# A change to a kernel

A Trainium2 kernel in raw Bass. Each change is traced through the code before it is run; then its result is given, and at the end why.

## The inputs

From the reference program:

~~~python
D_MODEL = 1024
BATCH = 1
SEQ = 256
DEPTH = 2
CTX_LEN = 256
GRID_W = 64
EPS = 1e-6
A_HEADS = 4
A_QK = 128
A_V = 256
A_WIDTH = A_HEADS * A_V
A_CHUNK = 64
F_BIAS_LO = 3.0
F_BIAS_HI = 6.0
B_HEADS = 8
B_QK = 64
B_V = 128
B_WIDTH = B_HEADS * B_V
B_QBLOCK = 128
ROPE_AXIS_DIM = B_QK // 2
ROPE_THETA = 10000.0
C_GROUPS = 4
C_GROUP_DIM = 256
C_WIDTH = C_GROUPS * C_GROUP_DIM
N_BRANCH = 3
COL_SIZES = (
    A_HEADS * A_QK, A_HEADS * A_QK, A_WIDTH, 4 * A_HEADS, A_WIDTH, A_WIDTH,
    B_HEADS * 2 * B_QK, B_HEADS * 2 * B_QK, B_WIDTH, B_WIDTH,
    C_WIDTH, C_WIDTH,
    N_BRANCH * D_MODEL,
)
D_IN = 2 * A_HEADS * A_QK + 3 * A_WIDTH + 4 * A_HEADS + 4 * B_HEADS * B_QK + 2 * B_WIDTH + 2 * C_WIDTH + N_BRANCH * D_MODEL
HEAD_DIM = 64
MEM_LEN = 256
Q_BLOCK = 128
NEG = -1e30
A_HEADS_2 = 8
A_KV_HEADS = 2
B_KV_HEADS = 2
B_WINDOW = 128
C_HEADS = 8
C_Q_RANK = 256
C_KV_RANK = 128
C_NOPE = 64
C_ROPE = 32
C_V = 64
D_HEADS = 8
D_WIN_R = 8
D_WIN_C = 16
X_HEADS = 4
def setup_inputs(seed=0):
    out = dict(first_inputs(seed))
    for name, value in second_inputs(seed + 1).items():
        if name != "x":
            out[name + "_2"] = value
    return out
def setup_inputs(seed=0):
    import zlib
    import numpy as np
    out = dict(_drawn_inputs(seed))
    spreads = {}
    factors = {'norm_w': 7.103,
     'a_norm_w': 8.0,
     'q_norm_w': 8.0,
     'k_norm_w': 8.0,
     'lambda_q1': 6.69,
     'lambda_k1': 5.162,
     'lambda_q2': 5.05,
     'lambda_k2': 6.487,
     'subln_w': 8.0,
     'g_mix_2': 3.146,
     'g_qa_2': 8.0,
     'g_ka_2': 8.0,
     'sink_b_2': 64.0,
     'g_cq_2': 8.0,
     'g_ckv_2': 8.0,
     'rpb_d_2': 4.803,
     'g_xq_2': 7.324,
     'g_mem_2': 4.435,
     'g_ffn_2': 3.16}
    for name, (base, spread) in spreads.items():
        noise = np.random.default_rng([zlib.crc32(name.encode()), seed]).standard_normal(out[name].shape)
        drawn = base * np.exp(spread * noise) if base else spread * noise
        out[name] = jnp.asarray(drawn.astype(out[name].dtype))
    for name, factor in factors.items():
        out[name] = (out[name] * factor).astype(out[name].dtype)
    return out
~~~

## The kernel

This version passes the check below. Parts that the changes do not touch are left out, as marked.

~~~python
import math
from contextlib import ExitStack
import numpy as np
import concourse.bass as bass
from concourse import mybir
F32 = mybir.dt.float32
F32R = mybir.dt.float32r
I32 = mybir.dt.int32
ALU = mybir.AluOpType
ACT = mybir.ActivationFunctionType
AX = mybir.AxisListType.X
EPS = 1e-6
# ... lines 13 to 22 left out
def plan_units():
    us = []
    def add(tag, parts, k0=0, kn=8, kind="conv"):
        us.append((tag, kind, k0, kn, parts))
# ... lines 27 to 39 left out
    def merge(br, base):
        mg = lambda j: ("w_in", l, r(base + 128 * j, base + 128 * j + 128))
        wx = lambda j: (f"w_{br}_out", l, r(128 * j, 128 * j + 128))
        for j in range(8):
            add("m_" + br, [mg(0), mg(1)] if j == 0 else [wx(j - 1), mg(j + 1) if j < 7 else wx(7)])
            if (q := ada_at(l, br, j)) is not None:
# ... lines 46 to 92 left out
    for l in range(2):
# ... lines 94 to 103 left out
        else:
# ... lines 105 to 112 left out
            add("uq", [("w_uq_2", 0, r(0, 768))], kn=2)
            add("ukv", [("w_ukv_2", 0, r(0, 1024))], kn=1)
# ... lines 115 to 118 left out
        for j in range(2):
            add("x_o", [("w_xo_2", l, r(512 * j, 512 * j + 512))], kn=4)
# ... lines 121 to 123 left out
        for j in range(8):
            add("dn", [("w_down_2", l, r(128 * j, 128 * j + 128))], k0=0, kn=11)
            add("dn", [("w_down_2", l, r(128 * j, 128 * j + 128))], k0=11, kn=11)
# ... lines 127 to 143 left out
    def mark(self, *events, by=1):
        self.n += by
        for event in events:
            self.at[event] = self.n
        return self.sem, by
# ... lines 149 to 154 left out
    def wait_ge(self, signal, *events):
        if not self.real:
            return
        v = max(signal.at[event] for event in events)
        if self.seen.get(signal.name, 0) < v:
            self.seen[signal.name] = v
            self.x.wait_ge(signal.sem, v)
    def wait_own(self, signal):
        if self.real and signal.n and self.seen.get(signal.name, 0) < signal.n:
            self.seen[signal.name] = signal.n
            self.x.wait_ge(signal.sem, signal.n)
def program(nc, wpk, xin, memt, vec, tabs, tabs2, rpb, out):
# ... lines 167 to 176 left out
    words = [kn * sum(len(p[2]) for p in parts) for _, _, _, kn, parts in units]
    ctx = ExitStack()
    with ctx:
# ... lines 180 to 183 left out
        PS = ctx.enter_context(nc.psum_tensor("PS", [128, 8, 512], F32))
        X = sb("X", [128, 8, 512])
        HY = sb("HY", [128, 2, 8192], F32R)
# ... lines 187 to 205 left out
        pe_step = signal("pe_step")
        hi_split = signal("hi_split")
        act_step = signal("act_step")
        lo_split = signal("lo_split")
        dve_step = signal("dve_step")
        pool_step = signal("pool_step")
# ... lines 212 to 238 left out
        def bank(b):
            return PS[:, b]
        def v2(b):
            return bank(b).rearrange("p (a c) -> p a c", a=2)
        def hy(base, kn, n):
            parts = HY[:, :, base:base + kn * n].rearrange("p s (k t) -> p s k t", k=kn)
            return parts[:, 0], parts[:, 1], parts
# ... lines 246 to 252 left out
        def unit_view(buf, u):
            kn = units[u][3]
            return buf[:, 0:words[u]].rearrange("p (k c) -> p k c", k=kn)
# ... lines 256 to 282 left out
        Y2, _, GA, GB = (hy(2048 * i, 8, 256) for i in range(4))
# ... lines 284 to 399 left out
        kraw, sqk = tm(4608, [2, 256]), tm(1536, [256])
        kr, cw, kw = tm(1536, [1, 256]), tm(0, [2, 256]), tm(512, [1, 256])
        csq, ksq = tm(1024, [2, 256]), tm(768, [1, 256])
        QD, KD, VD, QC, KC, VC_ = tm(7168, [4, 256]), tm(8192, [4, 256]), tm(9216, [2, 512]), tm(2560, [8, 256]), tm(5120, [8, 256]), tm(0, [2, 8, 64])
        def g_of(j):
            return tm(5120 + 512 * (j % 4), [2, 256])
        gu_free = 2
        def gu_banks(j):
            b = (2, 4, 0)[j % 3]
            return PS[:, b:b + 2]
        def dn_bank(j):
            return (0, 2)[j % 2]
        low_sums = [tm(1536 * i, [2, 256]) for i in range(2)]
        def x_keys(l, h):
            return xk[:, h] if l == 0 else X[:, h, 0:256]
        def x_values(l, h, kb):
            return xv[:, kb, 128 * h:128 * h + 128] if l == 0 else X[:, 4 + 2 * kb + h // 2, 128 * (h % 2):128 * (h % 2) + 128]
        def s_bank(stage, h):
            return (2, 3, 6, 7)[h % 4]
        def y_bank(stage, h):
            if stage[0] == "x":
                return bank(h)
            return bank(h // 2 % 2)
        def outputs_of(stage, p):
            return (2 * p, 2 * p + 1) if stage[0] == "x" else (p,)
# ... lines 425 to 430 stand in the diff
        def head_rc(h, qt):
            return colS[:, 8 * (h % 4) + 6 + qt:8 * (h % 4) + 7 + qt]
        pair_rc = [tm(4608 + 256 * i, [2, 128]) for i in range(2)]
        def pair_roots(p):
            c = 16 * (p % 2)
            return colS[:, c:c + 16].rearrange("p (h e) -> p e h", h=2)[:, 6:8]
        ident_r, window_r = HY[:, 0, 2048:2176], HY[:, 0, 2176:2432].rearrange("p (q k) -> p q k", q=2)
        window = winm.rearrange("p q k -> p (q k)")[:, 128:384]
        nsink = small[:, 40:48]
        def sink_pair(h):
            c = 8 * (h % 4)
            return colS[:, c:c + 16].rearrange("p (a b) -> p a b", a=2)[:, :, 0:2]
        def stage_of(l):
            return (("ab", "cd")[l], 0)
        def out_bank(l, j, h):
            return h + 2 * (j % 2) if l else h
        def value_bank(j):
            return 0 if j == 2 else 2 + j % 2
        def c_gate(l, g, c):
            return c_z[:, c, 256 * (g % 2):256 * (g % 2) + 256] if l else c_z[:, c]
        def tensor_program(P):
            free = {}
            def mm(o, l, r, start=True, stop=True):
                return P.x.matmul(o, l, r, start=start, stop=stop)
            def turned(o, i):
# ... lines 456 to 468 left out
            def proj_t(o, u, c0, m, hl, ready, k0, kn, t0, n, *events, start=True, stop=True):
                w, v = weights(u)
                for k in range(kn):
                    split_done(u, k)
                    if ready:
                        P.wait_ge(*ready(k0 + k))
                    t = mm3(o, w[:, k, c0:c0 + m], v[:, k, c0:c0 + m], hl[0][:, k0 + k, t0:t0 + n],
                            hl[1][:, k0 + k, t0:t0 + n], start and k == 0, stop and k == kn - 1)
                t.then_inc(*projected.mark(*events))
            def proj_halves(o, u, c0, hl, ready, k0, kn, *events, start=True, stop=True):
                w, v = weights(u)
                for k in range(kn):
# ... lines 481 to 483 left out
                    t = mm(o[:, 0:256], v[:, k, c0:c0 + 128], hl[0][:, k0 + k], False, stop and k == kn - 1)
                t.then_inc(*projected.mark(*events))
            def proj_k(o, u, hl, ready, kn, tt0, *events):
                w, v = weights(u)
                for k in range(kn):
# ... lines 489 to 491 left out
                    t = mm3(o, hl[0][:, k, tt0:tt0 + 128], hl[1][:, k, tt0:tt0 + 128], w[:, k, 0:256], v[:, k, 0:256],
                            k == 0, k == kn - 1)
# ... lines 494 to 581 left out
            def branch_a(l):
# ... lines 583 to 604 left out
                def queries(h):
                    u = place["a_qk", 4 * l + h]
                    P.wait_ge(dve_step, ("a_z", l, h - 1, 0))
                    proj_t(bank(0)[:, 0:N], u, 0, 128, H, ready, 0, 8, t0, N, ("a_q", l, h))
                def keys(h):
                    u = place["a_qk", 4 * l + h]
                    P.wait_ge(dve_step, ("a_z", l, h - 1, 1))
                    proj_t(bank(1), u, 128, 128, H, ready, 0, 8, 0, 512, ("a_k", l, h), ("unit", u))
# ... lines 613 to 637 left out
                def o_gate(h):
                    u = place["a_o", 4 * l + h]
                    for c in range(2):
                        P.wait_ge(act_step, ("a_v", l, h, c))
                        proj_t(bank(c)[:, 0:N], u, 128 * c, 128, H, ready, 0, 8, t0, N, ("a_o", l, h, c), *([("unit", u)] if c else []))
# ... lines 643 to 664 left out
                for h in range(4):
# ... lines 666 to 682 left out
                    for c in range(2):
                        P.wait_ge(act_step, ("a_o", l, h, c))
                        proj_t(bank(c)[:, 0:N], u, 128 * c, 128, H, ready, 0, 8, t0, N, ("a_z", l, h, c), *([("unit", u)] if c else []))
# ... lines 686 to 715 left out
            def merge(l, br, last):
                t0, N = lay(l)
                def gate(u, c, j, *events):
# ... lines 719 to 724 left out
                    proj_t(bank(j % 2)[:, 0:N], u, c, 128, H, h_ready(l), 0, 8, t0, N, ("m_gate", l, br, j), *events)
                def value(u, c, j, *events):
# ... lines 727 to 733 left out
                    proj_t(bank(2 + j % 2)[:, 0:N], u, c, 128, YB, lambda k: ((dve_step if br == "a" else pool_step), ("YB", l, br, k)), 0, 8, t0, N,
                           ("m_value", l, br, j), *events)
                for j in range(8):
# ... lines 737 to 760 left out
                    if (q := ada_at(l, br, j)) is not None:
# ... lines 762 to 764 left out
            def merge_b(l):
                t0, N = lay(l)
                base = B_BASE[l]
                def modulation(j):
                    if (q := ada_at(l, "b", j)) is not None and q < 22:
# ... lines 770 to 790 left out
                for j in range(8):
# ... lines 792 to 799 left out
                    proj_t(bank(j % 2)[:, 0:N], u, 128 * (j % 2), 128, H, h_ready(l), 0, 8, t0, N, ("m_gate", l, "b", j),
# ... lines 801 to 856 left out
            def branch_b(l):
# ... lines 858 to 875 left out
                for n in range(B_BASE[l]):
# ... lines 877 to 879 left out
                    if (a := B_QK[l].get(n % B_PER[l])) is not None:
                        for c, x in enumerate("qk"):
                            P.wait_ge(pool_step, ("b_ready", l, p, x, 1))
# ... lines 883 to 909 left out
            def branch_c(l):
# ... lines 911 to 913 left out
                P.wait_ge(pool_step, "half")
# ... lines 915 to 927 left out
                for g in range(4):
# ... lines 929 to 937 left out
                    for c in range(2):
# ... lines 939 to 944 left out
                        proj_t(bank(c)[:, 0:N], u, 128 * c, 128, H, ready, 0, 8, t0, N, ("c_z", l, g, c), *([("unit", u)] if c else []))
# ... lines 946 to 959 left out
            def project_out(l):
# ... lines 961 to 978 left out
                for j in range(4):
                    u = place["w_out", 4 * l + j]
                    for h in range(2):
# ... lines 982 to 984 left out
                        else:
                            proj_t(bank(out_bank(l, j, h))[:, 0:N], u, 128 * h, 128, H, merged_ready, 0, 8, t0, N,
# ... lines 987 to 1010 left out
                return lambda k: (dve_step, (name, k))
            def mem(k):
                return dve_step, ("mem_low", k)
            def two(u, b, hl, ready, event):
                for c in range(2):
                    proj_t(bank(b)[:, 256 * c:256 * c + 256], u, 128 * c, 128, hl, ready, 0, 8, 0, 256, event, *([("unit", u)] if c else []))
            def by_steps(b, u, c0, hl, ready, kn, *events):
                w, v = weights(u)
                for k in range(kn):
                    split_done(u, k)
                    P.wait_ge(*ready(k))
                    for c in range(2):
                        at = c0 + 128 * c
                        t = mm3(bank(b)[:, 256 * c:256 * c + 256], w[:, k, at:at + 128], v[:, k, at:at + 128], hl[0][:, k, 0:256], hl[1][:, k, 0:256],
                                k == 0 and c == 0, k == kn - 1 and c == 1)
                t.then_inc(*projected.mark(*events))
            def twok(u, b, hl, ready, event):
                for i in range(2):
                    proj_k(bank(b)[:, 256 * i:256 * i + 256], u, hl, ready, 8, 128 * i, event, *([("unit", u)] if i else []))
            def resid(stage, tag, n_units, kn, cols, first_free):
                l = stage[1]
                for j in range(n_units):
                    u = place[tag, j + (n_units * l if tag == "x_o" else 0)]
                    for i in range(cols // 256):
                        b = i % 2 if cols > 256 else j % 2
# ... lines 1036 to 1045 stand in the diff
                    if stage[0] == "ab" and s == 4:
                        P.wait_ge(act_step, "window")
                    for h in (2 * s, 2 * s + 1):
                        need(h)
                        P.wait_ge(*freed(stage, h - 4)) if s >= 2 else first_s(h)
                    banded = stage[0] == "ab" and s >= 4
                    for qt in range(2):
                        for h in (2 * s, 2 * s + 1):
                            t = mm(v2(s_bank(stage, h))[:, qt], qf(h, qt), kf(h), qt == 0 or not banded, not banded)
                            if qt and not banded:
                                t.then_inc(*pe_step.mark((stage, "s", h)))
                    if banded:
                        for h in (2 * s, 2 * s + 1):
                            for qt in range(2):
                                o = 128 * (1 - qt)
                                t = mm(v2(s_bank(stage, h))[:, qt, o:o + 128], ident_r, window_r[:, qt], False, qt == 1)
                            t.then_inc(*pe_step.mark((stage, "s", h)))
                def denominators(p):
                    for h in (2 * p, 2 * p + 1):
                        if stage[0] == "x":
                            P.wait_ge(dve_step, (stage, "rc", h))
                        ofree(h)
                    if stage[0] == "x":
                        for h in (2 * p, 2 * p + 1):
                            for qt in range(2):
                                t = turned(y_bank(stage, h)[:, 256 + 128 * qt:384 + 128 * qt], head_rc(h, qt).to_broadcast([128, 128]))
                            t.then_inc(*pe_step.mark((stage, "den", h)))
                        return
                    P.wait_ge(pool_step, (stage, "rc_wide", p))
                    for qt in range(2):
                        t = turned(y_bank(stage, 2 * p)[:, 256 + 128 * qt:384 + 128 * qt], pair_rc[p % 2][:, qt])
                    t.then_inc(*pe_step.mark((stage, "den", 2 * p), (stage, "den", 2 * p + 1)))
                def values(p):
                    for h in (2 * p, 2 * p + 1):
                        P.wait_ge(act_step, (stage, "wt", h))
                    for kb in range(2):
                        for h in (2 * p, 2 * p + 1):
                            t = mm(ofun(h), vf(h, kb), SMT[:, h % 2, kb], kb == 0, kb == 1)
                            if kb:
                                t.then_inc(*pe_step.mark((stage, "pv", h)))
# ... lines 1086 to 1094 left out
                if stage[0] == "x":
# ... lines 1096 to 1100 left out
                    denominators(0)
                    values(0)
                    turns(1)
                    denominators(1)
# ... lines 1105 to 1107 left out
                for s in range(n_heads // 2 + 2):
# ... lines 1109 to 1112 left out
                    if s + 1 < n_heads // 2:
                        scores(s + 1)
                    if s >= 2:
                        denominators(s - 2)
                        values(s - 2)
                    if 1 <= s <= n_heads // 2:
                        turns(s - 1)
            def memory(i, half, b):
                tag, j = ("x_k", "x_v")[i // 2], i % 2
                u = place[tag, j]
                if tag == "x_k":
                    proj_t(bank(b)[:, 256 * half:256 * half + 256], u, 128 * half, 128, M2, mem, 0, 8, 0, 256, (tag, 0, j),
# ... lines 1125 to 1133 left out
            def self_attention():
# ... lines 1135 to 1146 left out
                for i in range(4):
# ... lines 1148 to 1155 left out
                    for c in range(2):
                        proj_t(bank(j)[:, 256 * c:256 * c + 256], u, 128 * c, 128, GA, hm, 0, 8, 0, 256, ("ab_q", i),
# ... lines 1158 to 1197 left out
                def ofun(h):
                    return y_bank(("ab", 0), h)[64 * (h % 2):64 * (h % 2) + 64, 0:256]
# ... lines 1200 to 1210 left out
            def latent_attention():
# ... lines 1212 to 1214 left out
                by_steps(0, u, 0, GB, hm, 8, "cq", ("unit", u))
# ... lines 1216 to 1218 left out
                proj_t(bank(1)[:, 0:256], u, 0, 128, GB, hm, 0, 8, 0, 256, "ckv")
# ... lines 1220 to 1255 left out
                for h in range(8):
                    b = h // 2 % 2
                    P.wait_ge(act_step, ("qc", h // 2 - 2) if h >= 4 else ("d_v", b))
                    proj_t(bank(b)[0:96, 256 * (h % 2):256 * (h % 2) + 256], u, 96 * h, 96, CQ, None, 0, 2, 0, 256, ("qc", h // 2),
# ... lines 1260 to 1267 left out
                for h in range(8):
# ... lines 1269 to 1273 left out
                    proj_t(bank(b)[0:64, 256 * (h % 2):256 * (h % 2) + 256], u, 128 * h, 64, CKV, None, 0, 1, 0, 256, ("kc", h // 2))
# ... lines 1275 to 1289 left out
                def ofun(h):
                    return y_bank(("cd", 0), h)[64 * (h % 2):64 * (h % 2) + 64, 0:256]
# ... lines 1292 to 1303 left out
            def second_block(l):
# ... lines 1305 to 1319 left out
                def last_queries(c):
                    u = place["x_q", 2 * l + 1]
                    P.wait_ge(dve_step, (stage_of(l), "x", 3))
                    proj_t(bank(1)[:, 256 * c:256 * c + 256], u, 128 * c, 128, GA, normed(f"gxq{l}"), 0, 8, 0, 256, ("xq", l, 1),
# ... lines 1324 to 1363 left out
                for j in range(8):
                    for i in range(2):
# ... lines 1366 to 1368 left out
                        proj_halves(bank(dn_bank(j)), u, 0, MID, lambda k: (pool_step, ("mid", l, k)), 11 * i, 11,
                                    ("dn", l, j, i), ("unit", u), start=i == 0, stop=i == 1)
            P.wait_ge(consts_in, "first")
            P.wait_ge(pool_step, "constants")
# ... lines 1373 to 1416 left out
        def scalar_program(A):
            def act(o, i, f, *events, **kw):
                return A.x.activation(o, i, f, **kw).then_inc(*act_step.mark(*events))
            def convert(u):
                if u is None:
# ... lines 1422 to 1424 left out
                if (before := unit_before(u)) is not None:
# ... lines 1426 to 1437 left out
            def high(u, part):
                n, c, s, r = words[u], cut_of(u), slot(u), ring_slot(u)
                a, z = (0, c) if part == 0 else (c, n)
                A.wait_ge(raw_in[r], u)
                A.x.activation(wh[:, s, a:z], raw[:, r, a:z], ACT.Copy).then_inc(*hi_split.mark((u, part)))
# ... lines 1443 to 1464 left out
            def branch_a(l):
# ... lines 1466 to 1482 left out
                if l:
                    A.wait_ge(pool_step, ("m_sum", l - 1, "c", 7))
# ... lines 1485 to 1603 left out
            def merge(l, br, last):
                t0, N = lay(l)
                def gate(j):
                    A.wait_ge(projected, ("m_gate", l, br, j))
                    if j >= 3:
                        if br == "a":
                            A.wait_ge(dve_step, ("m_value", l, br, j - 3))
                        else:
                            A.wait_ge(pool_step, ("m_sum", l, br, j - 3))
# ... lines 1613 to 1616 left out
                def merged(ks):
                    for k in ks:
                        A.wait_ge(projected, ("m_gate", l, br, 7))
                        A.wait_ge(pool_step, ("m_sum", l, br, k))
# ... lines 1621 to 1656 left out
            def slot_b(l, n, chunk=None):
# ... lines 1658 to 1671 left out
                if chunk is not None:
# ... lines 1673 to 1715 left out
            def branch_b(l):
                t0, N = lay(l)
                for n in range(B_BASE[l]):
                    slot_b(l, n, n - 1 if n else None)
                    if (a := B_QK[l].get(n % B_PER[l])) is not None:
# ... lines 1721 to 1731 left out
            def branch_c(l):
# ... lines 1733 to 1741 left out
                def gated(g):
                    A.wait_ge(pool_step, ("c_y", l, g, 1))
# ... lines 1744 to 1749 left out
                for g in range(4):
                    for b in seqs:
# ... lines 1752 to 1754 left out
                        else:
                            A.wait_ge(pool_step, ("m_sum", l, "b", 7))
# ... lines 1757 to 1760 left out
                    for c in range(2):
                        A.wait_ge(projected, ("c_z", l, g, c))
                        if g > l:
                            A.wait_ge(pool_step, ("c_y", l, g - 1 - l, 1))
# ... lines 1765 to 1803 left out
            def ahead_high(name, k):
                act(NORMED[name][0][:, k], X2[:, k], ACT.Copy, (name, "hi", k), scale=vcol(name, k))
# ... lines 1806 to 1809 left out
            def ahead(name, k):
                if NORMED[name] is not None:
# ... lines 1812 to 1822 left out
            def head_tokens():
                A.wait_ge(mem_in, "head")
                for k in range(8):
                    if k == 4:
                        high(converted[0], 0)
                    act(MEM_HL[0][:, k], MEM[:, k], ACT.Copy, ("head_hi", k), scale=vcol("gmem1", k))
                high(converted[0], 1)
# ... lines 1830 to 1840 left out
            def heads(stage, n_heads, masked, scale, sink, between):
                def first(h):
# ... lines 1843 to 1849 left out
                    if sink(h) is not None and h % 2:
                        A.wait_ge(dve_step, (stage, "sink_arg", h))
                        act(sink_pair(h - 1), sink_pair(h - 1), ACT.Exp, (stage, "sink", h))
                def transposed(h):
                    A.wait_ge(pe_step, (stage, "wt", h))
                    if h >= 2:
                        A.wait_ge(pe_step, (stage, "pv", h - 2))
                    act(SMT[:, h % 2], v2(4 + h % 2), ACT.Copy, (stage, "wt", h))
                def denominators(i):
                    A.wait_ge(pe_step, (stage, "pv", last_head(stage, i)))
                    if i >= 2:
                        A.wait_ge(dve_step, (stage, "o", i - 2))
                    act(den_sb[:, i % 2], y_bank(stage, last_head(stage, i))[:, 256:512], ACT.Copy, (stage, "den", i))
                def high(i):
                    A.wait_ge(dve_step, (stage, "o", i))
                    act(Y2[0][:, i], y_sb[:, i % 2], ACT.Copy, (stage, "y", i))
                if stage[0] == "x":
                    first(0)
                    first(1)
                    between(0)
                    transposed(0)
                    transposed(1)
                    between(1)
                    first(2)
                    first(3)
                    denominators(0)
                    denominators(1)
                    transposed(2)
                    transposed(3)
                    high(0)
                    high(1)
                    between(2)
                    denominators(2)
                    denominators(3)
                    high(2)
                    high(3)
                    return
                for s in range(n_heads // 2 + 2):
                    if s < n_heads // 2:
                        first(2 * s)
                        first(2 * s + 1)
                    if s == 1:
                        transposed(0)
# ... lines 1893 to 1910 stand in the diff
                used("ab_k", 0)
                norm_copy("gmix0")
                A.wait_ge(projected, "ab_v")
                A.wait_ge(dve_step, ("gmix0", "root"))
                for i in range(2):
                    act(VV[:, i], v2(1)[:, i], ACT.Copy, "ab_v", scale=inv[:, i:i + 1])
                used("ab_v", 0)
                for i in range(4):
                    kind, j = divmod(i, 2)
                    A.wait_ge(projected, ("ab_q", i))
                    if kind == 0:
                        act(tm(512 * j, [512]), bank(j), ACT.Square, ("ab_qsq", j))
                    used("ab_q", i)
                exp_table()
                memory(2, 0)
                def between(s):
                    if s == 0:
                        memory(3, 1)
                    if s < 4:
                        used_part("x_v", s // 2, s % 2)
                    if s == 1:
                        A.wait_ge(consts_in, "second")
                        act(ident_r, ident, ACT.Copy)
                        act(window_r.rearrange("p q k -> p (q k)"), window, ACT.Copy, "window")
                heads(("ab", 0), 16, lambda h: False, lambda h, qt: 0.125,
# ... lines 1936 to 2046 left out
            A.wait_ge(pool_step, "sc_zero")
# ... lines 2048 to 2094 left out
        def vector_program(D):
            def tt(o, a, b, op, *events):
                return D.x.tensor_tensor(o, a, b, op).then_inc(*dve_step.mark(*events))
            def ts(o, a, x1, x2, op0, op1, *events):
                if op1 is None:
# ... lines 2100 to 2105 left out
            def convert(u):
                if u is None:
# ... lines 2108 to 2110 left out
                D.x.tensor_tensor(wl[:, s, 0:c], raw[:, r, 0:c], wh[:, s, 0:c], ALU.subtract).then_inc(*lo_split.mark((u, 0)))
                D.wait_ge(hi_split, (u, 1))
                D.x.tensor_tensor(wl[:, s, c:n], raw[:, r, c:n], wh[:, s, c:n], ALU.subtract).then_inc(*lo_split.mark(u))
            def used(tag, j):
                convert(unit_after(place[tag, j]))
            def low_part(u, part):
# ... lines 2117 to 2119 left out
                D.x.tensor_tensor(wl[:, s, a:z], raw[:, r, a:z], wh[:, s, a:z], ALU.subtract).then_inc(*lo_split.mark(u if part else (u, 0)))
            def used_part(tag, j, part):
# ... lines 2122 to 2125 left out
                D.x.tensor_tensor(wl[:, s, a:z], raw[:, r, a:z], wh[:, s, a:z], ALU.subtract).then_inc(*lo_split.mark(u if part else (u, 0)))
            def root(y, t, ss, *events, more=None, eps=0.0):
                v = ss
                D.wait_own(dve_step)
                if more is not None or eps:
                    v = small[:, 48:48 + y.shape[1]]
                    if more is not None:
# ... lines 2133 to 2156 left out
            def lam(l):
# ... lines 2158 to 2163 left out
                tt(small[:, 4:5], small[:, 3:4], small[:, 2:3], ALU.subtract)
# ... lines 2165 to 2195 left out
            def modulated1():
                D.wait_ge(pe_step, ("rstd", 1))
                for k in range(9):
# ... lines 2199 to 2203 left out
                    if k:
                        D.wait_ge(act_step, ("H", 1, k - 1))
                        for c, tg in GROUPS:
                            stt(H[1][:, k - 1, tg:tg + 256], xs[:, k - 1, tg:tg + 256], ada[:, 1, k - 1, c:c + 1],
                                H[0][:, k - 1, tg:tg + 256], ALU.add, ALU.subtract, ("H", 1, k - 1))
# ... lines 2209 to 2216 left out
            def head_lows(i):
                for k in (2 * i, 2 * i + 1):
                    D.wait_ge(act_step, ("H", 0, k))
                    tt(H[1][:, k], xs[:, k], H[0][:, k], ALU.subtract, ("H", 0, k))
            def branch_a(l):
# ... lines 2222 to 2228 left out
                stt(a_g[:, 1], a_gt, 0.0, a_g[:, 0], ALU.min, ALU.subtract)
# ... lines 2230 to 2242 left out
                for d in range(2):
                    tt(a_r[d], a_bs[d], a_m[d], ALU.subtract)
                    tt(a_c[d], a_i[d], a_bs[d], ALU.subtract, ("a_rc", l))
# ... lines 2246 to 2257 left out
                for h in range(4):
# ... lines 2259 to 2284 left out
                    den = a_den[:, :, i0:4]
                    D.wait_own(dve_step)
                    stt(den, den, -1.0, den, ALU.mult, ALU.max)
                    D.wait_own(dve_step)
                    tt(den, den, a_cm.rearrange("p (d i) h -> p d i h", d=2)[:, :, i0:4, h], ALU.max)
                    D.wait_own(dve_step)
                    D.x.reciprocal(den, den).then_inc(*dve_step.mark())
# ... lines 2292 to 2324 left out
            def outputs(l, h):
# ... lines 2326 to 2331 left out
                tt(YB[1][:, 2 * h:2 * h + 2, t0:512], a_z[:, :, 0:N], YB[0][:, 2 * h:2 * h + 2, t0:512], ALU.subtract,
                   ("YB", l, "a", 2 * h), ("YB", l, "a", 2 * h + 1))
            def merge(l, br):
# ... lines 2335 to 2345 left out
                def merged(ks):
                    for k in ks:
                        D.wait_ge(act_step, ("merged", l, k))
                        tt(H[1][:, k, t0:512], Y[:, k, t0:512], H[0][:, k, t0:512], ALU.subtract, ("merged", l, k))
                if br == "a":
                    outputs(l, 3)
                for j in range(8):
# ... lines 2353 to 2365 left out
                    if (q := ada_at(l, br, j)) is not None:
# ... lines 2367 to 2372 left out
            def merge_b(l):
                t0, N = lay(l)
                base = B_BASE[l]
                def modulation(j):
                    if (q := ada_at(l, "b", j)) is not None and q < 22:
# ... lines 2378 to 2400 left out
            def slot_b(l, n, chunk=None, unit=()):
# ... lines 2402 to 2420 left out
                if pg := B_OUT[l].get(n):
                    heads_, events = b_out(l, *pg)
                    D.wait_ge(act_step, events[0])
                    stt(YB[1][:, heads_, t0:512], bank(6).rearrange("p (h t) -> p h t", h=1 + l), small[:, 34 + l:35 + l],
                        YB[0][:, heads_, t0:512], ALU.mult, ALU.subtract, *events)
                if chunk is not None:
# ... lines 2427 to 2463 left out
            def branch_b(l):
# ... lines 2465 to 2469 left out
                else:
                    D.wait_ge(pool_step, ("b_ready", 0, 3, "k", 1))
# ... lines 2472 to 2480 left out
            def branch_c(l):
                t0, N = lay(l)
                s0 = 0 if l == 0 else 1
                def output(g):
                    for kc in range(2):
# ... lines 2486 to 2489 left out
                        if g:
                            D.wait_ge(pool_step, ("YB", l, "c", 2 * g - 2))
                        cp(y[:, :, 0:256:128], even[:, :, 0:129:128])
                        tt(y[:, :, 1:128], even[:, :, 1:128], odd, ALU.subtract)
# ... lines 2494 to 2546 left out
            def memory_low(k):
                D.wait_ge(act_step, ("mem_hi", k))
                stt(M2[1][:, k], MT[:, k], vcol("gmem0", k), M2[0][:, k], ALU.mult, ALU.subtract, ("mem_low", k))
            def head_tokens():
                for k in range(8):
# ... lines 2552 to 2554 left out
                    stt(MEM_HL[1][:, k], MEM[:, k], vcol("gmem1", k), MEM_HL[0][:, k], ALU.mult, ALU.subtract, ("head_low", k))
# ... lines 2556 to 2569 left out
            def low(name, k):
                if NORMED[name] is not None:
                    D.wait_ge(act_step, (name, "hi", k))
                    D.wait_own(dve_step)
                    stt(NORMED[name][1][:, k], X2[:, k], vcol(name, k), NORMED[name][0][:, k], ALU.mult, ALU.subtract, (name, k))
# ... lines 2575 to 2582 left out
            def heads(stage, n_heads, scale, mask, sink, between=None):
                def first(h):
# ... lines 2585 to 2589 left out
                    if mask(h) is not None:
# ... lines 2591 to 2598 left out
                    D.wait_own(dve_step)
                    if h >= 4:
                        D.wait_ge(pe_step, (stage, "wt", h - 4))
                    if sink(h) is not None:
                        i = sink(h)
                        ts(nb, mx, -sc_, nsink[:, i:i + 1], ALU.mult, ALU.min, (stage, "nb", h))
                        D.wait_own(dve_step)
                        ts(mx, nb, vcol("sink", i), None, ALU.add, None, (stage, "sink_arg", h))
                    elif sc_ is None:
                        stt(nb, mx, -1.0, invq, ALU.mult, ALU.mult, (stage, "nb", h))
                    else:
                        ts(nb, mx, -sc_, None, ALU.mult, None, (stage, "nb", h))
                def share(h):
                    c = 8 * (h % 4)
                    mx, sm_, rc = colS[:, c:c + 2], colS[:, c + 4:c + 6], colS[:, c + 6:c + 8]
                    D.wait_ge(act_step, (stage, "exp", h))
                    if sink(h) is not None:
                        D.wait_ge(act_step, (stage, "sink", h | 1))
                        tt(sm_, sm_, mx, ALU.add)
                        D.wait_own(dve_step)
                    if h >= 4 and stage[0] == "x":
                        D.wait_ge(pe_step, (stage, "den", h - 4))
                    elif h >= 4:
                        D.wait_ge(pool_step, (stage, "rc_wide", h // 2 - 2))
                    D.x.reciprocal(rc, sm_).then_inc(*dve_step.mark((stage, "rc", h)))
# ... lines 2624 to 2632 stand in the diff
                    tt(Y2[1][:, i], y_sb[:, i % 2], Y2[0][:, i], ALU.subtract, (stage, "y", i))
                if stage[0] == "x":
                    first(0)
                    first(1)
                    share(0)
                    share(1)
                    first(2)
                    first(3)
                    between(0)
                    share(2)
                    share(3)
                    normed_out(0)
                    normed_out(1)
                    low_out(0)
                    low_out(1)
                    between(1)
                    normed_out(2)
                    normed_out(3)
                    low_out(2)
                    low_out(3)
                    return
                for s in range(n_heads // 2 + 2):
                    if s < n_heads // 2:
                        first(2 * s)
                        first(2 * s + 1)
                    if between:
# ... lines 2659 to 2665 stand in the diff
                    for p in written(s, n_heads):
                        for i in outputs_of(stage, p):
                            normed_out(i)
                for i in outputs_of(stage, n_heads // 2 - 1):
                    low_out(i)
            def resid(stage, tag, base, n_units, cols, name):
                def updated(x):
                    D.wait_ge(projected, (stage, "x", x))
                    tt(X2[:, 2 * x:2 * x + 2], v2(x % 2), X2[:, 2 * x:2 * x + 2], ALU.add, (stage, "x", x))
                def lows(a, z):
                    for k in range(a, z):
                        low(name, k)
                def squares_of(a, z):
                    for k in range(a, z):
                        squared(name, k)
                updated(0)
                if cols == 256:
                    used(tag, base)
                updated(1)
                if cols == 256:
                    lows(0, 2)
                    squares_of(1, 2)
                    used(tag, base + 1)
                    updated(2)
                    lows(2, 4)
# ... lines 2691 to 2705 left out
            def rope(key, dst, src, n, table, m, b):
                D.wait_ge(pe_step, (key, "rot"))
                D.wait_own(dve_step)
                for i in range(n):
                    tt(tB[0:m, i], bank(b)[0:m, 256 * i:256 * i + 256], table[0:m, 1], ALU.mult, key + "_rot")
                    D.wait_own(dve_step)
                    D.wait_ge(pool_step, (key, i))
# ... lines 2713 to 2766 left out
            def latent_attention():
# ... lines 2768 to 2786 left out
                for i in range(4):
# ... lines 2788 to 2797 left out
                    if i == 1:
                        D.wait_ge(act_step, "cq_hi")
                        D.wait_own(dve_step)
                        tt(CQ[1], cw, CQ[0], ALU.subtract, "cq")
# ... lines 2802 to 2812 left out
                    if i == 3:
                        D.wait_ge(act_step, "ckv_hi")
                        D.wait_own(dve_step)
                        tt(CKV[1], kw, CKV[0], ALU.subtract, "ckv")
# ... lines 2817 to 2828 left out
            def second_block(l):
# ... lines 2830 to 2854 left out
                def scaled(j):
                    D.wait_ge(act_step, ("gu_low", l, j))
                    if j >= 4:
                        D.wait_ge(pool_step, ("mid", l, j - 4))
# ... lines 2859 to 2937 left out
        def pool_program(G):
            def tt(o, a, b, op, *events):
                return G.x.tensor_tensor(o, a, b, op).then_inc(*pool_step.mark(*events))
            def merge(l, br):
                t0, N = lay(l)
                def total(j):
                    sg = TMG[:, 512 * (j % 3):512 * (j % 3) + N]
                    G.wait_ge(dve_step, ("m_value", l, br, j))
# ... lines 2946 to 2952 left out
            def merge_b(l):
                t0, N = lay(l)
                for j in range(8):
                    G.wait_ge(dve_step, ("m_value", l, "b", j))
                    tt(Y[:, j, t0:512], Y[:, j, t0:512], B_GATES[j][:, 0:N], ALU.add, ("m_sum", l, "b", j))
            def branch_b(l):
                G.wait_ge(rest_in, "all")
                if l == 0:
                    for t in range(2):
                        G.x.tensor_copy(CS[:, t, 512:641], CS[:, t, 0:129]).then_inc(*pool_step.mark())
                        G.x.tensor_copy(CS[:, t, 641:768], CS[:, t, 257:384]).then_inc(*pool_step.mark("half"))
                G.wait_own(pool_step)
                G.wait_ge(dve_step, ("b_tables", l))
# ... lines 2966 to 2971 left out
                for n in range(1, B_BASE[l] + 1):
                    p, kind, t_ = b_chunk(l, n - 1)
                    if kind in "qk" and t_ == 3:
                        c = "qk".index(kind)
                        ones = lambda x, m: x.unsqueeze(1).to_broadcast([128, m, 64])
                        if kind == "k" or l == 0:
                            G.wait_ge(dve_step, ("b_norm", l, p, kind, 0))
                            x = b_qn[c][:, 0:2].rearrange("p t (g d) -> p (t g) d", d=64)
                            tt(x, x, ones(b_w[:, c], 8), ALU.mult)
                        G.wait_ge(dve_step, ("b_norm", l, p, kind, 1))
                        G.wait_own(pool_step)
# ... lines 2983 to 2987 left out
                        G.wait_own(pool_step)
# ... lines 2989 to 2991 left out
                        G.wait_own(pool_step)
                        tt(b_qn[c][:, 2:4], b_qn[c][:, 2:4], b_m2, ALU.add, ("b_ready", l, p, kind, 1))
            def branch_c(l):
                t0, N = lay(l)
                def product(g):
                    for kc in range(2):
                        G.wait_ge(act_step, ("c_z", l, g, kc))
                        G.wait_ge(dve_step, ("c_even", l, g, kc))
                        tt(c_y[:, kc, 0:N], c_y[:, kc, 0:N], c_gate(l, g, kc), ALU.mult, ("c_y", l, g, kc))
                def gated(g):
                    G.wait_ge(act_step, ("YB", l, "c", 2 * g))
                    G.wait_own(pool_step)
                    tt(YB[1][:, 2 * g:2 * g + 2, t0:512], c_y[:, :, 0:N], YB[0][:, 2 * g:2 * g + 2, t0:512], ALU.subtract,
                       ("YB", l, "c", 2 * g), ("YB", l, "c", 2 * g + 1))
                for g in range(4):
                    if g:
                        product(g - 1)
                    if g:
                        gated(g - 1)
                product(3)
                gated(3)
            def rope(key, src, n, table, m):
                G.wait_ge(pe_step, (key, "rot"))
                for i in range(n):
                    tt(src[0:m, i], src[0:m, i], table[0:m, 0], ALU.mult, (key, i))
            def second_block(l):
                if l == 0:
                    G.wait_ge(consts_in, "second")
                    for i in range(4):
                        if i == 2:
                            rope("ab_k0", kraw[:, 0:1], 1, rope2d, 128)
                            rope("ab_k1", kraw[:, 1:2], 1, rope1d, 128)
                        if i == 3:
                            rope("ab_q0", tm(2560, [2, 256]), 2, rope2d, 128)
                    rope("ab_q1", tm(3072, [2, 256]), 2, rope2d, 128)
                    for j in range(2):
                        rope(f"ab_q{2 + j}", tm(3584 + 512 * j, [2, 256]), 2, rope1d, 128)
                else:
                    for i in range(3):
# ... lines 3031 to 3042 stand in the diff
                for j in range(22):
                    if j:
                        mid(j - 1)
                mid(21)
            for o, v in ((o1024, 1 / 1024), (o128, 1 / 128), (o256, 1 / 256), (one, 1.0)):
                G.x.memset(o, v).then_inc(*pool_step.mark("constants"))
            G.x.memset(sc[:], 0.0).then_inc(*pool_step.mark("sc_zero"))
            G.wait_ge(act_step, ("ada_row", NADA - 1))
            G.x.memset(Y[:], NEG).then_inc(*pool_step.mark("neg"))
            for l in range(2):
                merge(l, "a")
                branch_b(l)
                merge_b(l)
                branch_c(l)
                merge(l, "c")
            for l in range(2):
                second_block(l)
        def sync_program(S):
            def load(u):
                if u in early:
                    f = early[u]
                    before = [v for v in early if v < u and early[v] == f]
                    if before:
                        S.wait_ge(pe_step, ("unit", before[-1]))
                    S.x.dma_start(first_slots[f], wpk[u]).then_inc(*first_in[f].mark(u, by=16))
# ... lines 3068 to 3091 left out
            for u in range(len(units)):
# ... lines 3093 to 3102 left out
                if u == place["a_o", 0]:
                    S.wait_ge(pool_step, "neg")
# ... lines 3105 to 3131 left out
        signals = [projected, pe_step, hi_split, act_step, lo_split, dve_step, pool_step, *raw_in, *first_in,
# ... lines 3133 to 3217 left out
def kernel(**inputs):
    import concourse.bacc as bacc
    from concourse.bass_utils import run_bass_kernel_spmd
    ins = {k: np.asarray(v) for k, v in inputs.items()}
# ... lines 3222 to 3234 left out
    for u, (tag, kind, k0, kn, parts) in enumerate(units):
        c = sum(len(p[2]) for p in parts)
        dst = wpk[u, :, 0:kn * c].reshape(128, kn, c)
        a = 0
        for name, l, cols in parts:
            w = src[name][l][128 * k0:128 * (k0 + kn)]
            w = w[:, cols.start:cols.stop] if isinstance(cols, range) else w[:, cols]
            dst[:, :, a:a + len(cols)] = w.reshape(kn, 128, len(cols)).transpose(1, 0, 2)
# ... lines 3243 to 3277 left out
~~~

## The check

Each version is built for the chip and then run in the instruction-level simulator with its race detector on. The run must end, and the outputs must be finite and agree with the reference within bounds. A version can fail by a data race, a semaphore race, a deadlock, NaN or inf, wrong values, a read of memory that it has not written, or a refusal by the build. The simulator fills memory that was never written with NaN and refuses most reads of bytes that still belong to an earlier tile.

## Change 1, to the kernel above

~~~diff
--- before.py
+++ after.py
@@ -425,6 +425,8 @@
         def written(s, n_heads):
             last = n_heads // 2
             return [p for p in ((s - 3,) if s < last else (s - 3, s - 2) if s == last else (s - 2,)) if p >= 0]
+        def part_step(stage, i):
+            return pool_step if stage[0] != "x" and i < 6 else dve_step
         def last_head(stage, i):
             return i if stage[0] == "x" else 2 * i + 1
         y_sb, den_sb = tm(1024, [2, 256]), wtab[:].rearrange("p (a q) -> p a q", a=2)
@@ -1036,10 +1038,10 @@
                         x = (cols // 256) * j + i
                         P.wait_ge(*first_free(b)) if x < 2 else P.wait_ge(dve_step, (stage, "x", x - 2))
                         if tag == "x_o" and x == 0:
-                            by_steps(b, u, 0, Y2, lambda k: (dve_step, (stage, "y", k)), kn, (stage, "x", x))
+                            by_steps(b, u, 0, Y2, lambda k: (part_step(stage, k), (stage, "y", k)), kn, (stage, "x", x))
                             continue
                         for c in range(2):
-                            proj_t(bank(b)[:, 256 * c:256 * c + 256], u, 256 * i + 128 * c, 128, Y2, lambda k: (dve_step, (stage, "y", k)),
+                            proj_t(bank(b)[:, 256 * c:256 * c + 256], u, 256 * i + 128 * c, 128, Y2, lambda k: (part_step(stage, k), (stage, "y", k)),
                                    0, kn, 0, 256, (stage, "x", x), *([("unit", u)] if c and i == cols // 256 - 1 else []))
             def heads(stage, n_heads, qf, kf, vf, ofun, first_s, first_t, ofree, need, between=None):
                 def scores(s):
@@ -1893,18 +1895,13 @@
                         transposed(1)
                     if between:
                         between(s)
-                    if 2 <= s != n_heads // 2:
-                        for i in outputs_of(stage, s - 2):
-                            denominators(i)
                     if 2 <= s <= n_heads // 2:
                         transposed(2 * s - 2)
                         transposed(2 * s - 1)
-                    if s == n_heads // 2:
-                        for i in outputs_of(stage, s - 2):
-                            denominators(i)
                     for p in written(s, n_heads):
                         for i in outputs_of(stage, p):
-                            high(i)
+                            if part_step(stage, i) is dve_step:
+                                high(i)
             def self_attention():
                 A.wait_ge(projected, "ab_k")
                 act(sqk, bank(0)[:, 0:256], ACT.Square, "ab_ksq")
@@ -2624,9 +2621,9 @@
                 def normed_out(i):
                     h = last_head(stage, i)
                     D.wait_ge(pe_step, (stage, "pv", h))
-                    D.wait_ge(act_step, (stage, "den", i))
+                    D.wait_ge(act_step if stage[0] == "x" else pool_step, (stage, "den", i))
                     if i >= 2:
-                        D.wait_ge(dve_step, (stage, "y", i - 2))
+                        D.wait_ge(part_step(stage, i - 2), (stage, "y", i - 2))
                     tt(y_sb[:, i % 2], y_bank(stage, h)[:, 0:256], den_sb[:, i % 2], ALU.mult, (stage, "o", i))
                 def low_out(i):
                     D.wait_ge(act_step, (stage, "y", i))
@@ -2659,7 +2656,8 @@
                         between(s)
                     for p in written(s - 1, n_heads):
                         for i in outputs_of(stage, p):
-                            low_out(i)
+                            if part_step(stage, i) is dve_step:
+                                low_out(i)
                     if 1 <= s <= n_heads // 2:
                         share(2 * s - 2)
                         share(2 * s - 1)
@@ -3031,12 +3029,30 @@
                         rope(f"qc{i}", QC[:, 2 * i:2 * i + 2], 2, ropec, 96)
                     rope("qc3", QC[:, 6:8], 2, ropec, 96)
                 stage = stage_of(l)
-                for p in range(8):
+                def rc_wide(p):
                     G.wait_ge(dve_step, (stage, "rc", 2 * p + 1))
                     if p >= 2:
                         G.wait_ge(pe_step, (stage, "den", 2 * p - 4))
                     G.x.tensor_copy(pair_rc[p % 2].rearrange("p q (h c) -> p q h c", h=2),
                                     pair_roots(p).unsqueeze(3).to_broadcast([128, 2, 2, 64])).then_inc(*pool_step.mark((stage, "rc_wide", p)))
+                def parts(i):
+                    G.wait_ge(dve_step, (stage, "o", i))
+                    G.x.tensor_copy(Y2[0][:, i], y_sb[:, i % 2]).then_inc(*pool_step.mark((stage, "hi", i)))
+                    G.wait_own(pool_step)
+                    tt(Y2[1][:, i], y_sb[:, i % 2], Y2[0][:, i], ALU.subtract, (stage, "y", i))
+                def denominators(i):
+                    G.wait_ge(pe_step, (stage, "pv", 2 * i + 1))
+                    if i >= 2:
+                        G.wait_ge(dve_step, (stage, "o", i - 2))
+                    G.x.tensor_copy(den_sb[:, i % 2], y_bank(stage, 2 * i)[:, 256:512]).then_inc(*pool_step.mark((stage, "den", i)))
+                for s in range(1, 10):
+                    if s <= 8:
+                        rc_wide(s - 1)
+                    if s >= 2:
+                        denominators(s - 2)
+                    for p in written(s, 16):
+                        if p < 6:
+                            parts(p)
                 def mid(j):
                     G.wait_ge(act_step, ("mid", l, j))
                     tt(MID[1][:, j], g_of(j)[:, 1], MID[0][:, j], ALU.subtract, ("mid", l, j))
~~~

### Trace

1. The hunks in order.
- Hunk 1 adds `part_step(stage, i)`: `pool_step` for non-"x" stages with i < 6, otherwise `dve_step`.
- Hunk 2 (TensorE `resid`) makes the waits on `(stage, "y", k)` use `part_step`.
- Hunk 3 (ScalarE `heads`) removes both `denominators(i)` calls of the non-"x" path and restricts `high(i)` to i of 6 or more.
- Hunk 4 (VectorE `normed_out`) waits for `(stage, "den", i)` on `pool_step` outside "x", and for `(stage, "y", i - 2)` through `part_step`.
- Hunk 5 (VectorE) restricts `low_out` in the loop to i of 6 or more.
- Hunk 6 (GpSimd `second_block`) splits the `rc_wide` loop into a function and adds `parts(i)` (SBUF `y_sb` to `Y2[0]`, `Y2[1]`) and `denominators(i)` (`y_bank(...)[:, 256:512]` to `den_sb`).

2. Operand legality of the new GpSimd instructions. `parts` reads `y_sb = tm(1024, [2, 256])`, an SBUF temporary, and writes `Y2[0][:, i]`, a view of `HY`, declared by `sb`-like `("HY", [128, 2, 8192], F32R)` and used as a matmul moving operand. `Y2` is SBUF by use: TensorE reads `Y2` as operand; ScalarE's `high` wrote `Y2[0]` from `y_sb`. These are allowed for GpSimd.

3. `denominators` on GpSimd: `G.x.tensor_copy(den_sb[:, i % 2], y_bank(stage, 2 * i)[:, 256:512])`. What memory is the source? For a stage other than "x", `y_bank` returns `bank(h // 2 % 2)`. `bank(b)` returns `PS[:, b]`, and `PS = ctx.enter_context(nc.psum_tensor("PS", [128, 8, 512], F32))`. For i = 0 the head is 0, bank 0, columns 256 to 511; for i = 1, head 2, bank 1; for i = 7, head 14, bank 1. Every one is a PSUM address.
The Trainium skill's PSUM page states that GpSimd can neither read nor write PSUM, and that any GpSimd op with a PSUM operand fails the back end's BIR verifier. The instruction is on `G`, the GpSimd program: its function is `pool_program(G)`, beside `vector_program(D)`. `G.x` is the engine object on which `memset` and `tensor_tensor` are issued, and nothing routes it to another engine.

4. Does the passing code already make GpSimd read PSUM? The printed `pool_program` operands are `TMG`, `Y`, `B_GATES`, `CS`, `b_qn`, `c_y`, `YB`, `CS`, `pair_rc`, `colS` through `pair_roots`, `sc`, `MID[1]`, `g_of`. `g_of(j)` is a `tm` view, and `pair_rc` is a `tm` view. `Y[:, j, t0:512]` is memset by GpSimd and is 8 chunks wide; its declaration is left out, but `PS` occupies the whole PSUM: 8 banks of 512 fp32 each is 16 KiB per partition, the full size. So no other tensor can lie in PSUM unless by aliasing, and no printed GpSimd line names `bank`, `v2` or `PS`. In `rope`, VectorE reads the `bank(b)` half and GpSimd only multiplies `src` by `table`; that split is consistent with the rule. The new copy is the only printed GpSimd operand taken from a bank.

5. Is the copy reached on the path that gets built? `second_block(l)` is called for l in 0 and 1. `for s in range(1, 10)`: at s = 1, only `rc_wide(0)`; `written(1, 16)` with last = 8 gives s - 3 = -2, filtered out. At s = 2, `rc_wide(1)` and `denominators(0)`, whose source is `bank(0)[:, 256:512]`. At s = 9, `denominators(7)`. Eight such copies per block, sixteen in all, emitted unconditionally. The refusal is therefore met at the first `denominators(0)` of block 0, or when the built program is verified; either is before simulation.

6. Order of the rest, checked briefly. `written(s, 16)`: s = 3 gives p = 0, s = 4 gives 1, up to s = 7 giving 4; s = 8 gives 5 and 6; s = 9 gives 7. With `p < 6`, `parts` runs for 0 to 5, each once; ScalarE's `high` covers 6 and 7. This matches `part_step`.

7. Could GpSimd deadlock first? At s = 3 GpSimd does `rc_wide(2)`, `denominators(1)`, `parts(0)`. `rc_wide(2)` waits for `rc` of head 5 and `(stage, "den", 0)`. TensorE marks `den` 0 in its trip s = 2 by `denominators(0)`, which waits for `rc_wide` 0, issued at GpSimd trip 1. VectorE's `share(4)` at its trip s = 3 waits for `rc_wide` 0. `denominators(1)` waits for `pv` of head 3, marked by TensorE `values(1)` at s = 3.
VectorE's trip s = 3 ends with `normed_out(0)`, after `share(5)`; it needs `pv` 1 and `den` 0 of `pool_step`, done at GpSimd trip 2. Then `parts(0)` waits for `o` 0. At s = 4, `denominators(2)` waits for `o` 0, done. At s = 8, `denominators(6)` waits for `o` 4, which VectorE produces at s = 7. `parts(5)` and `parts(6)` belong to trip 8: VectorE issues `normed_out(5)` and `normed_out(6)` there, `o` 5 needing `y` 3 from `pool_step` (GpSimd trip 6), and `o` 6 needing `den` 6 (GpSimd trip 8, before `parts(5)`) and `y` 4 (GpSimd trip 7). `o` 7 needs `den` 7 at GpSimd trip 9, after `o` 5, and `y` 5 of `parts(5)`. No cycle shows in the printed lines; `ofree` and the `between` bodies are partly left out.

8. Reuse of `y_sb` and `den_sb`. `den_sb[:, i % 2]` is rewritten by `denominators(i)` only after `o` i - 2, which read it. `y_sb[:, i % 2]` is rewritten by `normed_out(i)` only after `y` i - 2; on `pool_step` that mark follows `parts` entirely, since both its instructions run on GpSimd with `G.wait_own(pool_step)` between. For i = 6 and 7 the prior is 4 and 5, on `pool_step`; no later i exists. What frees PSUM banks 0 and 1 for TensorE's next pair lies in `ofree`, whose definition is left out; the printed evidence shows `o` as a mark that follows the GpSimd read, so a wait on it would cover this.

9. `low_out(i)` on VectorE waits `act_step` for `(stage, "y", i)`, marked by `high`; it now runs only for 6 and 7. `part_step` names `dve_step` there, which `low_out` marks. For `resid`, k runs 0 to 7, and names match: 0 to 5 on `pool_step`, 6 and 7 on `dve_step`. For "x" stages nothing moves.

10. Weighing. Bookkeeping of events, buffers and trips closes as far as the printed lines go. The one fault is the source operand of the new denominator copy: a PSUM bank read by GpSimd, an engine with no PSUM port. It is certain on every schedule, is emitted sixteen times, and comes at build time, before any race or value can be seen. The forecast is that the build refuses the kernel on the GpSimd `tensor_copy` out of `y_bank`.

Verdict before the run: the build refuses it (chance of passing: 2 in 100).

### Result

The version was refused by the build.

~~~text
ValueError: I-24559 (InstTensorCopy): ins[0], tensor 'PS', is in PSUM, which the Pool engine (nc.gpsimd) cannot read or write, and the compiler refuses it. Issue this instruction on nc.vector or nc.scalar, or give it a tensor in SBUF
  line 3172, in _: pool_program(Lane(e, True))
  line 3075, in pool_program: second_block(l)
  line 3052, in second_block: denominators(s - 2)
  line 3047, in denominators: G.x.tensor_copy(den_sb[:, i % 2], y_bank(stage, 2 * i)[:, 256:512]).then_inc(*pool_step.mark((stage, "den", i)))
~~~

## Trying a fix

Step 3 found this fault: `ins[0], tensor 'PS'` is the `y_bank(stage, 2 * i)[:, 256:512]` source at line 3047, called from line 3052. ScalarE must make this copy again, and `normed_out` must wait for its `act_step` mark. `parts` stays on GpSimd.

~~~diff
--- before.py
+++ after.py
@@ -1896,7 +1896,13 @@
                     if between:
                         between(s)
+                    if 2 <= s != n_heads // 2:
+                        for i in outputs_of(stage, s - 2):
+                            denominators(i)
                     if 2 <= s <= n_heads // 2:
                         transposed(2 * s - 2)
                         transposed(2 * s - 1)
+                    if s == n_heads // 2:
+                        for i in outputs_of(stage, s - 2):
+                            denominators(i)
                     for p in written(s, n_heads):
                         for i in outputs_of(stage, p):
@@ -2622,5 +2628,5 @@
                     h = last_head(stage, i)
                     D.wait_ge(pe_step, (stage, "pv", h))
-                    D.wait_ge(act_step if stage[0] == "x" else pool_step, (stage, "den", i))
+                    D.wait_ge(act_step, (stage, "den", i))
                     if i >= 2:
                         D.wait_ge(part_step(stage, i - 2), (stage, "y", i - 2))
@@ -3041,14 +3047,7 @@
                     G.wait_own(pool_step)
                     tt(Y2[1][:, i], y_sb[:, i % 2], Y2[0][:, i], ALU.subtract, (stage, "y", i))
-                def denominators(i):
-                    G.wait_ge(pe_step, (stage, "pv", 2 * i + 1))
-                    if i >= 2:
-                        G.wait_ge(dve_step, (stage, "o", i - 2))
-                    G.x.tensor_copy(den_sb[:, i % 2], y_bank(stage, 2 * i)[:, 256:512]).then_inc(*pool_step.mark((stage, "den", i)))
                 for s in range(1, 10):
                     if s <= 8:
                         rc_wide(s - 1)
-                    if s >= 2:
-                        denominators(s - 2)
                     for p in written(s, 16):
                         if p < 6:
~~~

No printed GpSimd operand then lies in `PS`, and every `den` event has its `act_step` mark again, at the places of the passing version. `parts(0)` to `parts(5)` need only `o` marks, and `normed_out(6)` and `normed_out(7)` need `y` 4 and 5, issued in GpSimd trips 7 and 8, so no wait cycle shows. The remaining risk is a left-out wait that names an old `y` mark, or a reuse of `Y2` or `y_sb` that relied on ScalarE's order. A pass is likely. Chance of passing: 84 in 100.

The patched version passed the check.

The run confirms in the simulator that the build accepts the version, and that `parts`, `part_step` and the split of `high` and `low_out` hold with `den` back on `act_step`; it was not run on a chip. The patch cures the fault. The try says that ScalarE must make the copy again, which is too strict: the message allows VectorE as well, and going back to ScalarE is the choice that restores the passing version's place and mark. The patch gives up only the move of the denominator copies to GpSimd. Trip s = 9 of `for s in range(1, 10)` now does nothing; `range(1, 9)` would do, untested.

## Why change 1 failed

The rule is that GpSimd can neither read nor write PSUM; the Trainium skill's PSUM page states it, and the build enforces it. Before the change, ScalarE, which may read PSUM, copied the denominators out of the bank, and in these stages GpSimd took only SBUF operands. Since the `den` event is marked by whichever engine makes the copy, the wait in `normed_out` has to move with it.

On a chip. The build refuses this version, so no program exists and nothing reaches a chip.

The trace in hindsight. The forecast was right. Steps 3 and 5 decided it, and their counts hold.

One statement in step 7 is false: it places `parts(5)` and `parts(6)` in trip 8, but `if p < 6:` lets GpSimd issue only `parts(5)` there, as step 6 says; output 6 stays with `high` and `low_out`. Step 4's list of printed GpSimd operands is incomplete, leaving out `b_w`, `kraw`, `QC` and `o1024` among others; its conclusion stands, since no printed GpSimd line of the passing code names a bank. Step 2 argued from use that `HY` is in SBUF: the line `HY = sb("HY", [128, 2, 8192], F32R)` is printed, but the definition of `sb` is left out.

Steps 7 and 8 rested partly on the left-out `ofree` and `between` bodies. The deadlock asked about in step 7 was never run with the GpSimd denominators. For the patched version, which keeps `parts`, `part_step` and the split of `high` and `low_out`, the check settles that this bookkeeping holds in the simulator.

To carry over. When an evacuation copy is moved to GpSimd, follow each operand's helper down to its allocation: a source or destination that ends in `psum_tensor` cannot be used there, while a copy between SBUF views can move if the waits that it needs itself and the waits on its mark move with it.
